# A change to a kernel

A Trainium2 kernel in Tile. Each change is traced through the code before it is run; then its result is given, and at the end why.

## The inputs

From the reference program:

~~~python
D_MODEL = 1024
BATCH = 1
SEQ = 512
DEPTH = 2
HEAD_DIM = 64
DIFF_HEADS = 4
DIFF_VDIM = 2 * HEAD_DIM
SB_HEADS = 8
DIFF_WIDTH = DIFF_HEADS * DIFF_VDIM
SB_WIDTH = SB_HEADS * HEAD_DIM
MIX_WIDTH = DIFF_WIDTH + SB_WIDTH
DIFF_QK = DIFF_HEADS * 2 * HEAD_DIM
SB_QK = SB_HEADS * HEAD_DIM
IN_WIDTH = 2 * DIFF_QK + DIFF_WIDTH + 2 * SB_QK + SB_WIDTH
Q_BLOCK = 128
PEER_HEADS = 8
N_KEYS = 128
N_EXPERTS = N_KEYS * N_KEYS
PEER_TOPK = 16
HALF_Q = 128
QUERY_DIM = 2 * HALF_Q
TOKEN_CHUNK = 128
DEEPNORM_ALPHA = (2.0 * DEPTH) ** 0.25
DEEPNORM_BETA = (8.0 * DEPTH) ** -0.25
LN_EPS = 1e-5
RMS_EPS = 1e-5
kernel_name = "hymba_diff_stickbreak_peer_deepnorm"
_drawn_inputs = setup_inputs
def setup_inputs(seed: int = 0) -> dict:
    key = jax.random.key(seed)
    ks = jax.random.split(key, 16)
    f32 = jnp.float32
    beta = DEEPNORM_BETA
    col_scale = np.concatenate([np.ones(2 * DIFF_QK), np.full(DIFF_WIDTH, beta),
                                np.ones(2 * SB_QK), np.full(SB_WIDTH, beta)]).astype(np.float32)
    x = jax.random.normal(ks[0], (BATCH, SEQ, D_MODEL), f32)
    w_in = jax.random.normal(ks[1], (DEPTH, D_MODEL, IN_WIDTH), f32) * (D_MODEL ** -0.5) * jnp.asarray(col_scale)
    lam_q1 = 0.1 * jax.random.normal(ks[2], (DEPTH, HEAD_DIM), f32)
    lam_k1 = 0.1 * jax.random.normal(ks[3], (DEPTH, HEAD_DIM), f32)
    lam_q2 = 0.1 * jax.random.normal(ks[4], (DEPTH, HEAD_DIM), f32)
    lam_k2 = 0.1 * jax.random.normal(ks[5], (DEPTH, HEAD_DIM), f32)
    subln_g = 1.0 + 0.02 * jax.random.normal(ks[6], (DEPTH, DIFF_VDIM), f32)
    w_o = jax.random.normal(ks[7], (DEPTH, MIX_WIDTH, D_MODEL), f32) * (MIX_WIDTH ** -0.5) * beta
    ln1_g = 1.0 + 0.02 * jax.random.normal(ks[8], (DEPTH, D_MODEL), f32)
    ln1_b = 0.02 * jax.random.normal(ks[9], (DEPTH, D_MODEL), f32)
    w_query = jax.random.normal(ks[10], (DEPTH, D_MODEL, PEER_HEADS * QUERY_DIM), f32) * (D_MODEL ** -0.5)
    sub_keys = jax.random.normal(ks[11], (DEPTH, PEER_HEADS, 2, N_KEYS, HALF_Q), f32) * (HALF_Q ** -0.5)
    expert_u = jax.random.normal(ks[12], (DEPTH, N_EXPERTS, D_MODEL), f32) * (D_MODEL ** -0.5) * beta
    expert_v = jax.random.normal(ks[13], (DEPTH, N_EXPERTS, D_MODEL), f32) * beta
    ln2_g = 1.0 + 0.02 * jax.random.normal(ks[14], (DEPTH, D_MODEL), f32)
    ln2_b = 0.02 * jax.random.normal(ks[15], (DEPTH, D_MODEL), f32)
    return {"x": x, "w_in": w_in, "lam_q1": lam_q1, "lam_k1": lam_k1, "lam_q2": lam_q2,
            "lam_k2": lam_k2, "subln_g": subln_g, "w_o": w_o, "ln1_g": ln1_g, "ln1_b": ln1_b,
            "w_query": w_query, "sub_keys": sub_keys, "expert_u": expert_u, "expert_v": expert_v,
            "ln2_g": ln2_g, "ln2_b": ln2_b}
def setup_inputs(seed=0):
    import zlib
    import numpy as np
    out = dict(_drawn_inputs(seed))
    spreads = {}
    factors = {'lam_q2': 3.183, 'subln_g': 5.009}
    for name, (base, spread) in spreads.items():
        noise = np.random.default_rng([zlib.crc32(name.encode()), seed]).standard_normal(out[name].shape)
        drawn = base * np.exp(spread * noise) if base else spread * noise
        out[name] = __import__('jax').numpy.asarray(drawn.astype(out[name].dtype))
    for name, factor in factors.items():
        out[name] = (out[name] * factor).astype(out[name].dtype)
    return out
~~~

## The kernel

This version passes the check below.

~~~python
import math
from contextlib import ExitStack
import concourse.bass as bass
import concourse.tile as tile
from concourse import mybir
from concourse._compat import with_exitstack
from concourse.masks import make_identity
F32 = mybir.dt.float32
F32R = mybir.dt.float32r
BF16 = mybir.dt.bfloat16
I32 = mybir.dt.int32
U32 = mybir.dt.uint32
AF = mybir.ActivationFunctionType
ALU = mybir.AluOpType
AX = mybir.AxisListType
P = 128
D = 1024
S = 512
DC = D // P
DEPTH = 2
HD = 64
DH = 4
VD = 128
SH = 8
PH = 8
TOPK = 16
NSEL = PH * TOPK
ALPHA = (2.0 * DEPTH) ** 0.25
EPS = 1e-5
NEG = -1.0e30
SCALE = HD ** -0.5
SLOPES = [2.0 ** (-8.0 * (i + 1) / DH) for i in range(DH)]
ROWS = [(0, 1, 16), (1, 1, 8), (2, 1, 5), (3, 1, 4), (4, 1, 3), (5, 3, 2), (8, 8, 1)]
NCAND = sum(n * m for _, n, m in ROWS)
BLK_A = [0, 1]
BLK_B = [2, 3]
EC = 512
NEC = P * P // EC
GT = 32
HH = PH // 2
AHEAD = 7
TOK = [0, 1]
LAG = 2
NT = 4
NTG = len(BLK_B) * P // GT
@with_exitstack
def trunk(ctx: ExitStack, tc: tile.TileContext, x, w_in, lam, subln_g, w_o, ln1, ln2,
          w_query, keysT, u0, u1, v0, v1, ut, vd, out):
    nc = tc.nc
    ur, vr = [u0, u1], [v0, v1]
    const = ctx.enter_context(tc.tile_pool(name="const", bufs=1))
    prm = ctx.enter_context(tc.tile_pool(name="prm", bufs=2))
    stp = ctx.enter_context(tc.tile_pool(name="stp", bufs=4))
    t4p = ctx.enter_context(tc.tile_pool(name="t4p", bufs=18))
    hap = ctx.enter_context(tc.tile_pool(name="hap", bufs=3))
    lnp = ctx.enter_context(tc.tile_pool(name="lnp", bufs=2))
    gat = ctx.enter_context(tc.tile_pool(name="gat", bufs=6))
    d2p = ctx.enter_context(tc.tile_pool(name="d2p", bufs=17))
    sel = ctx.enter_context(tc.tile_pool(name="sel", bufs=2))
    sml = ctx.enter_context(tc.tile_pool(name="sml", bufs=6))
    psp = ctx.enter_context(tc.tile_pool(name="psp", bufs=8, space=bass.MemoryType.PSUM))
    drm = ctx.enter_context(tc.tile_pool(name="drm", bufs=1, space=bass.MemoryType.DRAM))
    def rows(ap, n):
        return bass.AP(tensor=ap.tensor, offset=ap.offset, ap=[[0, P], [1, n]])
    def psum():
        return psp.tile([P, 512], F32, name="ps")
    def st_tile(dt=F32):
        return stp.tile([P, 4, 512], dt, name="st")
    def t4(dt=F32):
        return t4p.tile([P, D], dt, name="t4")
    def a2(dt=F32):
        return d2p.tile([P, 512], dt, name="d2")
    def a2h():
        return d2p.tile([P, 1024], BF16, name="d2")
    def fold(t, k):
        return t.rearrange("p (a b) -> p a b", a=k)
    free = {"PE": 0.0, "DVE": 0.0, "ACT": 0.0, "POOL": 0.0, "DMA": 0.0}
    slack = {"PE": 0.0, "DVE": 0.0, "ACT": 0.0, "POOL": 2.0, "DMA": 10.0}
    done, clock, threads = {}, [0.0], []
    def cost(lat=0.0, **engines):
        return lat, engines
    def pick(**engines):
        eng = min(engines, key=lambda e: free[e] + engines[e])
        free[eng] += engines[eng]
        return eng
    def spawn(gen, lead):
        threads.append({"gen": gen, "lead": lead, "ready": clock[0], "next": None})
    def run_threads():
        def advance(th):
            th["next"] = next(th["gen"], StopIteration)
            if th["next"] is StopIteration:
                threads.remove(th)
        while threads:
            ready = []
            for th in list(threads):
                if th["next"] is None:
                    clock[0] = th["ready"]
                    advance(th)
                while isinstance(th["next"], str) and th["next"] in done:
                    th["ready"] = clock[0] = max(th["ready"], done[th["next"]])
                    advance(th)
                if th["next"] is StopIteration or isinstance(th["next"], str):
                    continue
                start = max([th["ready"]] + [free[e] - slack[e] for e in th["next"][1]])
                ready.append((start, th))
            first = min(t for t, _ in ready) + 5
            start, th = min((x for x in ready if x[0] <= first), key=lambda x: x[1]["ready"] - x[1]["lead"])
            lat, engines = th["next"]
            for e, c in engines.items():
                free[e] = max(free[e], start) + c
            tc.cur_priority = 100000 + int(10 * start)
            th["ready"] = start + (lat or max([c for e, c in engines.items() if e != "DMA"]))
            clock[0] = max([th["ready"]] + [free[e] for e in engines if e != "DMA"])
            advance(th)
    ident = const.tile([P, P], F32, name="ident")
    make_identity(nc, ident)
    ndist = const.tile([P, S], F32, name="ndist")
    nc.gpsimd.iota(ndist, pattern=[[1, S]], base=P - S, channel_multiplier=-1,
                   allow_small_or_imprecise_dtypes=True)
    nc.gpsimd.affine_select(out=ndist, in_=ndist, pattern=[[-1, S]],
                            compare_op=ALU.is_ge, fill=NEG, base=S - P, channel_multiplier=1)
    mask_s = const.tile([P, P], F32, name="mask_s")
    nc.vector.memset(mask_s, 1.0)
    nc.gpsimd.affine_select(out=mask_s, in_=mask_s, pattern=[[-1, P]],
                            compare_op=ALU.is_gt, fill=0.0, base=0, channel_multiplier=1)
    neg_s = const.tile([P, P], F32, name="neg_s")
    nc.vector.memset(neg_s, 0.0)
    nc.gpsimd.affine_select(out=neg_s, in_=neg_s, pattern=[[-1, P]],
                            compare_op=ALU.is_gt, fill=NEG, base=0, channel_multiplier=1)
    one = const.tile([P, 1], F32, name="one")
    nc.vector.memset(one, 1.0)
    iota_c = const.tile([P, NCAND, TOPK], BF16, name="iota_c")
    nc.gpsimd.iota(iota_c, pattern=[[1, NCAND], [0, TOPK]], base=0, channel_multiplier=0,
                   allow_small_or_imprecise_dtypes=True)
    iota_b = const.tile([P, P, NT], BF16, name="iota_b")
    nc.gpsimd.iota(iota_b, pattern=[[1, P], [0, NT]], base=0, channel_multiplier=0,
                   allow_small_or_imprecise_dtypes=True)
    wins = [const.tile([P, 32 * 32], F32, name=f"win{n}") for n in range(2)] if TOK else []
    for w in wins:
        nc.vector.memset(w, 0.0)
    mhalf = const.tile([P, DH], F32, name="mhalf")
    nc.vector.memset(mhalf, -0.5)
    hs = {}
    on_chip = set()
    for b in range(S // P):
        hs[b] = x[b * P:(b + 1) * P, :]
    hdram = {(l, k, b): drm.tile([P, D], F32, name=f"hd{l}{k}{b}")
             for l in range(DEPTH) for k in range(2) for b in BLK_B}
    gdram = [drm.tile([P, NTG, P, GT], F32, name=f"gd{l}") for l in range(DEPTH)]
    def load_h(b):
        if b in on_chip:
            return hs[b]
        t = hap.tile([P, D], F32, name="ha") if b in BLK_A else t4()
        nc.sync.dma_start(t, hs[b])
        if b in BLK_A:
            hs[b] = t
            on_chip.add(b)
        return t
    def transpose8(dst, src):
        for a in range(2):
            pt = psum()
            for c in range(4):
                nc.tensor.transpose(pt[:, c * P:(c + 1) * P], src[:, (4 * a + c) * P:(4 * a + c + 1) * P], ident)
            nc.scalar.copy(dst[:, 4 * a:4 * a + 4, :].rearrange("p c t -> p (c t)"), pt)
    def layer_norm(r, gb, a=""):
        yield cost(lat=3.0, DVE=1.4)
        st = sml.tile([P, 2, 6], F32, name=a + "ln_st", bufs=2)
        for i in range(2):
            nc.vector.bn_stats(out=st[:, i, :], in_=r[:, i * 512:(i + 1) * 512])
        mv = sml.tile([P, 2], F32, name=a + "ln_mv", bufs=2)
        nc.vector.bn_aggr(out=mv, in_=st)
        ve = sml.tile([P, 1], F32, name=a + "ln_ve", bufs=2)
        nc.vector.tensor_scalar_add(ve, mv[:, 1:2], EPS)
        rs = sml.tile([P, 1], F32, name=a + "ln_rs", bufs=2)
        nc.gpsimd.tensor_tensor(rs, ve, mhalf[:, 0:1], op=ALU.pow)
        yield cost(lat=3.2, DVE=2.9)
        nc.vector.tensor_scalar(r, r, mv[:, 0:1], rs, op0=ALU.subtract, op1=ALU.mult)
        nc.vector.tensor_mul(r, r, gb[0])
        nc.vector.tensor_add(r, r, gb[1])
    def ln_params(src, l, pool=None):
        gb = [(pool or lnp).tile([P, D], F32, name="row" if pool else "ln") for _ in range(2)]
        for n in range(2):
            nc.sync.dma_start(gb[n], rows(src[l, n], D))
        return gb
    LP = {}
    def layer_params(l):
        p = {}
        lamt = a2()[:, :4 * HD].rearrange("p (a b) -> p a b", a=4)
        nc.sync.dma_start(lamt.rearrange("p a b -> p (a b)"), rows(lam[l], 4 * HD))
        tmp = a2()
        s2 = sml.tile([P, 2], F32, name="lam_s")
        for i in range(2):
            nc.vector.scalar_tensor_tensor(tmp[:, :HD], lamt[:, 2 * i, :], 1.0, lamt[:, 2 * i + 1, :],
                                           op0=ALU.mult, op1=ALU.mult, accum_out=s2[:, i:i + 1])
        e2 = sml.tile([P, 2], F32, name="lam_e")
        nc.scalar.activation(e2, s2, AF.Exp)
        li = 0.8 - 0.6 * math.exp(-0.3 * l)
        p["nlam"] = prm.tile([P, 1], F32, name="nlam")
        nc.vector.scalar_tensor_tensor(p["nlam"], e2[:, 1:2], -li, e2[:, 0:1],
                                       op0=ALU.add, op1=ALU.subtract)
        p["sub_g"] = prm.tile([P, VD], F32, name="sub_g")
        nc.sync.dma_start(p["sub_g"], rows(subln_g[l], VD))
        nc.vector.tensor_scalar_mul(p["sub_g"], p["sub_g"], 1.0 - li)
        LP[l] = p
    def w_chunk(src, n):
        ts = []
        for a in range(2):
            t = st_tile()
            nc.sync.dma_start(t.rearrange("p c f -> p (c f)"), src[n, a])
            ts.append(t)
        return lambda c, s: ts[c // 4][:, c % 4, s]
    ALL = slice(0, 512)
    KV, SC, HT, HQ = {}, {}, {}, {}
    def pipeline(items, stages, skew, c):
        n = len(items)
        state = [None] * n
        for i in range(n + skew[-1]):
            yield c
            for k, stage in sorted(zip(skew, stages), key=lambda x: -x[0]):
                if 0 <= i - k < n:
                    state[i - k] = stage(items[i - k], state[i - k])
    def attention(l, b, q, mixT):
        kv = (b + 1) * P
        pr = LP[l]
        o_sb = fold(t4()[:, :512], DH)
        def scores(h, _):
            mx = sml.tile([P, 2], F32, name="mx")
            sm = sml.tile([P, 2], F32, name="smx")
            nmx = sml.tile([P, 2], F32, name="nmx")
            if 2 * kv <= 512:
                t = a2()
                t0 = [t[:, :kv], t[:, kv:2 * kv]]
            else:
                t0 = [a2()[:, :kv] for _ in range(2)]
            for m in range(2):
                sc = psum()
                r = slice(m * HD, (m + 1) * HD)
                for sb in range(b + 1):
                    nc.tensor.matmul(sc[:, sb * P:(sb + 1) * P], lhsT=q[r, h, :],
                                     rhs=KV[l, sb][0][r, h, :], start=True, stop=True)
                nc.vector.tensor_tensor_reduce(out=t0[m], in0=sc[:, :kv],
                                               in1=ndist[:, S - kv:], op0=ALU.add, op1=ALU.max,
                                               scale=1.0, scalar=-3.0e38, accum_out=mx[:, m:m + 1])
            nc.vector.tensor_scalar_mul(nmx, mx, -SLOPES[h])
            for m in range(2):
                nc.scalar.activation(t0[m], t0[m], AF.Exp, scale=SLOPES[h], bias=nmx[:, m:m + 1],
                                     accum_out=sm[:, m:m + 1])
            return t0, sm
        def weights(h, st):
            t0, sm = st
            rc = sml.tile([P, 2], F32, name="rc")
            nc.vector.reciprocal(rc, sm)
            nc.vector.tensor_mul(rc[:, 1:2], rc[:, 1:2], pr["nlam"])
            dg = sml.tile([P, 2, P], F32, name="dg", bufs=3)
            for m in range(2):
                nc.vector.tensor_scalar_mul(dg[:, m, :], ident, rc[:, m:m + 1])
            return t0, dg
        def combine(h, st):
            t0, dg = st
            aT = psum()
            for sb in range(b + 1):
                for m in range(2):
                    nc.tensor.matmul(aT[:, sb * P:(sb + 1) * P], lhsT=t0[m][:, sb * P:(sb + 1) * P],
                                     rhs=dg[:, m, :], start=(m == 0), stop=(m == 1))
            nc.scalar.copy(t0[0], aT[:, :kv])
            return t0[0]
        def values(h, aT):
            o_ps = psum()
            for sb in range(b + 1):
                nc.tensor.matmul(o_ps[:, :VD], lhsT=aT[:, sb * P:(sb + 1) * P],
                                 rhs=KV[l, sb][1][:, 0, h * VD:(h + 1) * VD],
                                 start=(sb == 0), stop=(sb == b))
            nc.scalar.copy(o_sb[:, h, :], o_ps[:, :VD])
        per = max(1, 512 // kv)
        def sb_scores(pair, _):
            res = []
            for heads in pair:
                z, e = psum(), a2()
                w = kv * len(heads)
                for i, hd in enumerate(heads):
                    g, j = divmod(hd, 2)
                    r = slice(j * HD, (j + 1) * HD)
                    for sb in range(b + 1):
                        nc.tensor.matmul(z[:, i * kv + sb * P:i * kv + (sb + 1) * P], lhsT=q[r, 4 + g, :],
                                         rhs=KV[l, sb][0][r, 4 + g, :], start=True, stop=True)
                nc.scalar.activation(e[:, :w], z[:, :w], AF.Abs)
                nc.scalar.activation(e[:, :w], e[:, :w], AF.Exp, scale=-1.0)
                res.append((heads, z, e, w))
            return res
        def sb_logs(pair, st):
            for heads, z, e, w in st:
                nc.scalar.activation(e[:, :w], e[:, :w], AF.Ln, bias=1.0)
            return st
        def sb_sums(pair, st):
            for heads, z, e, w in st:
                n = len(heads)
                diag = e[:, :w].rearrange("p (n k) -> p n k", n=n)[:, :, kv - P:]
                nc.vector.scalar_tensor_tensor(e[:, :w], z[:, :w], 0.0, e[:, :w], op0=ALU.max, op1=ALU.add)
                nc.vector.tensor_tensor(diag, diag, mask_s.unsqueeze(1).to_broadcast([P, n, P]), op=ALU.mult)
                for i in range(n):
                    er = e[:, i * kv:(i + 1) * kv][:, ::-1]
                    nc.vector.tensor_tensor_scan(out=er, data0=one.to_broadcast([P, kv]), data1=er,
                                                 initial=0.0, op0=ALU.mult, op1=ALU.add)
                nc.vector.tensor_sub(e[:, :w], z[:, :w], e[:, :w])
                nc.vector.tensor_tensor(diag, diag, neg_s.unsqueeze(1).to_broadcast([P, n, P]), op=ALU.add)
            return st
        def sb_weights(pair, st):
            for heads, z, e, w in st:
                nc.scalar.activation(e[:, :w], e[:, :w], AF.Exp)
            return st
        def sb_turn(pair, st):
            for heads, z, e, w in st:
                wT = psum()
                for c in range(0, w, P):
                    nc.tensor.transpose(wT[:, c:c + P], e[:, c:c + P], ident)
                nc.scalar.copy(e[:, :w], wT[:, :w])
            return st
        def sb_values(pair, st):
            for heads, z, e, w in st:
                oT = psum()
                for i, hd in enumerate(heads):
                    g, j = divmod(hd, 2)
                    for sb in range(b + 1):
                        nc.tensor.matmul(oT[j * HD:(j + 1) * HD, i * P:(i + 1) * P],
                                         lhsT=KV[l, sb][1][:, 1, hd * HD:(hd + 1) * HD],
                                         rhs=e[:, i * kv + sb * P:i * kv + (sb + 1) * P],
                                         start=(sb == 0), stop=(sb == b))
                g, j = divmod(heads[0], 2)
                r = slice(j * HD, (j + 1) * HD)
                nc.scalar.copy(mixT[r, DH + g:DH + g + len(heads), :],
                               oT[r, :len(heads) * P].rearrange("p (n t) -> p n t", t=P))
        f = kv / 512
        for_diff = cost(lat=3.0, PE=(b + 1) * 0.86, DVE=1.2 * f + 0.7, ACT=1.6 * f + 0.6)
        yield from pipeline(list(range(DH)), (scores, weights, combine, values), (0, 1, 2, 3), for_diff)
        done[f"diff {l} {b}"] = clock[0]
        yield f"sb {l} {b}"
        yield cost(lat=4.0, DVE=1.8)
        ss = sml.tile([P, DH], F32, name="ss")
        junk = a2()
        for h in range(DH):
            nc.vector.scalar_tensor_tensor(junk[:, :VD], o_sb[:, h, :], 1.0, o_sb[:, h, :], op0=ALU.mult,
                                           op1=ALU.mult, accum_out=ss[:, h:h + 1])
        nc.vector.tensor_scalar(ss, ss, 1.0 / VD, EPS, op0=ALU.mult, op1=ALU.add)
        rms = sml.tile([P, DH], F32, name="rms")
        nc.gpsimd.tensor_tensor(rms, ss, mhalf, op=ALU.pow)
        units = [list(range(i + j, i + j + 2 * per, 2)) for i in range(0, SH, 2 * per) for j in range(2)]
        g = kv * per / 512
        pairs = [units[i:i + 2] for i in range(0, len(units), 2)]
        n = len(pairs)
        for_sb = cost(lat=4.0, PE=(b + 1) * per * 1.2 * n / (n + 3), DVE=(3.8 * g + per) * n / (n + 3),
                      ACT=(5 * g + 0.6 + 2.6) * n / (n + 3))
        yield from pipeline(pairs, (sb_scores, sb_logs, sb_sums, sb_weights, sb_turn, sb_values),
                            (0, 0, 0, 1, 2, 3) if b == 0 else (0, 0, 1, 2, 2, 3), for_sb)
        yield cost(lat=2.0, DVE=0.8, PE=0.9, ACT=0.5)
        for h in range(DH):
            nc.vector.scalar_tensor_tensor(o_sb[:, h, :], o_sb[:, h, :], rms[:, h:h + 1], pr["sub_g"],
                                           op0=ALU.mult, op1=ALU.mult)
        dT = psum()
        for h in range(DH):
            nc.tensor.transpose(dT[:, h * P:(h + 1) * P], o_sb[:, h, :], ident)
        nc.scalar.copy(mixT[:, 0:DH, :].rearrange("p c t -> p (c t)"), dT)
    def mixer(l, blks, order, tails):
        hq = {}
        for b in blks:
            if l > 0:
                yield f"h {l} {b}"
            yield cost(lat=1.0, PE=1.8, ACT=1.0)
            h = load_h(b)
            hq[b] = [fold(t4(), DC)]
            transpose8(hq[b][0], h)
            KV[l, b] = (fold(t4(), 2 * DH), fold(t4(), 2))
        for n, key in ((1, "dk"), (2, "dv"), (0, "dq"), (4, "sk"), (5, "sv"), (3, "sq")):
            o = int(key[0] == "s")
            for b in blks:
                yield cost(PE=6.9, ACT=0.5, **({"DMA": 5.8} if b == blks[0] else {}))
                if b == blks[0]:
                    w = w_chunk(w_in[l], n)
                hT = hq[b][0]
                if key == "dq":
                    hq[b].append(fold(t4(), DC))
                ps = psum()
                if key[1] == "v":
                    for c in range(DC):
                        nc.tensor.matmul(ps, lhsT=hT[:, c, :], rhs=w(c, ALL),
                                         start=(c == 0), stop=(c == DC - 1))
                    nc.scalar.copy(KV[l, b][1][:, o, :], ps)
                else:
                    for f in range(4):
                        for c in range(DC):
                            nc.tensor.matmul(ps[:, f * P:(f + 1) * P], lhsT=w(c, slice(f * P, (f + 1) * P)),
                                             rhs=hT[:, c, :], start=(c == 0), stop=(c == DC - 1))
                    if key[1] == "k":
                        nc.scalar.copy(KV[l, b][0][:, 4 * o:4 * o + 4, :].rearrange("p a b -> p (a b)"), ps)
                    else:
                        for f in range(4):
                            nc.scalar.activation(hq[b][1][:, 4 * o + f, :], ps[:, f * P:(f + 1) * P], AF.Copy,
                                                 scale=SCALE if o else SCALE / SLOPES[f])
            if key in ("dq", "sq"):
                for b in blks:
                    done[("d %d %d" if o == 0 else "sb %d %d") % (l, b)] = clock[0]
            if key == "dq":
                for b, after in order:
                    spawn(heads(l, b, after, hq[b]), 50.0 if (l, b) == (0, 0) else 4.0)
                for tail in tails:
                    spawn(mixer_out(l, tail, hq), 50.0 if (l, tail[0]) == (0, 0) else 4.0)
    def heads(l, b, after, hq):
        if after:
            yield after
        yield from attention(l, b, hq[1], hq[0])
        done[f"mixed {l} {b}"] = clock[0]
    def mixer_out(l, tail, hq):
        r = {}
        for b in tail:
            yield f"mixed {l} {b}"
        for n in range(2):
            for b in tail:
                yield cost(PE=6.9, DVE=0.6, **({"DMA": 5.8} if b == tail[0] else {}))
                if b == tail[0]:
                    w = w_chunk(w_o[l], n)
                if n == 0:
                    r[b] = load_h(b)
                mo = psum()
                for c in range(DC):
                    nc.tensor.matmul(mo, lhsT=hq[b][0][:, c, :], rhs=w(c, ALL),
                                     start=(c == 0), stop=(c == DC - 1))
                rn = r[b][:, n * 512:(n + 1) * 512]
                nc.vector.scalar_tensor_tensor(rn, rn, ALPHA, mo, op0=ALU.mult, op1=ALU.add)
        gb = ln_params(ln1, l)
        for b in tail:
            yield from layer_norm(r[b], gb)
            yield cost(lat=2.0, PE=1.8, ACT=1.0)
            transpose8(hq[b][0], r[b])
            if b in BLK_B:
                hs[b] = hdram[l, 0, b]
                nc.sync.dma_start(hs[b], r[b])
        for n in range(4):
            for b in tail:
                yield cost(PE=7.8, ACT=1.0, **({"DMA": 6.1} if b == tail[0] else {}))
                if b == tail[0]:
                    w = w_chunk(w_query[l], n)
                    keys = fold(a2(), 4)
                    nc.sync.dma_start(keys, keysT[l, :, 4 * n:4 * n + 4, :])
                if n % 2 == 0:
                    SC.setdefault((l, b), []).append(fold(t4(), 8))
                    if n == 0 and b in BLK_B:
                        spawn(gates(l, b), 6.0)
                ps = psum()
                for f in range(4):
                    for c in range(DC):
                        nc.tensor.matmul(ps[:, f * P:(f + 1) * P], lhsT=w(c, slice(f * P, (f + 1) * P)),
                                         rhs=hq[b][0][:, c, :], start=(c == 0), stop=(c == DC - 1))
                qT = a2()
                nc.scalar.copy(qT, ps)
                sp = psum()
                for f in range(4):
                    nc.tensor.matmul(sp[:, f * P:(f + 1) * P], lhsT=qT[:, f * P:(f + 1) * P], rhs=keys[:, f, :],
                                     start=True, stop=True)
                nc.scalar.copy(SC[l, b][n // 2][:, 4 * (n % 2):4 * (n % 2) + 4, :].rearrange("p a b -> p (a b)"), sp)
                if n % 2:
                    done[f"scores {l} {b} {n // 2}"] = clock[0]
        for b in tail:
            if b in BLK_B:
                HT[b] = hq[b][0]
                xlo, xhi = HQ[b] = [fold(t4(F32R), DC) for _ in range(2)]
                nc.scalar.activation(xhi, hq[b][0], AF.Copy)
                nc.vector.tensor_tensor(xlo, hq[b][0], xhi.bitcast(F32), op=ALU.subtract)
            done[f"scores {l} {b}"] = clock[0]
    def best16(rows, val, pos):
        lo, hi = slice(0, 8), slice(8, 16)
        for s, h, p in rows:
            nc.vector.max(out=val(h, p, lo), in_=s)
        for s, h, p in rows:
            nc.vector.max_index(out=pos(h, p, lo), in_max=val(h, p, lo), in_values=s)
        for s, h, p in rows:
            nc.vector.match_replace(out=s, in_to_replace=val(h, p, lo), in_values=s, imm_value=NEG)
        for s, h, p in rows:
            nc.vector.max(out=val(h, p, hi), in_=s)
        for s, h, p in rows:
            nc.vector.max_index(out=pos(h, p, hi), in_max=val(h, p, hi), in_values=s)
    def select(l, b, half, idf, gate):
        yield f"scores {l} {b} {half}"
        yield "select"
        del done["select"]
        sc = SC[l, b][half]
        tmp = a2()
        tv = tmp[:, 0:128].rearrange("p (h a k) -> p h a k", h=HH, a=2)
        ti = tmp[:, 128:256].rearrange("p (h a k) -> p h a k", h=HH, a=2).bitcast(U32)
        tf = tmp[:, 256:384].rearrange("p (h a k) -> p h a k", h=HH, a=2)
        bv = fold(tmp[:, 384:448], HH)
        bp = fold(tmp[:, 448:512], HH).bitcast(U32)
        yield cost(DVE=0.9 * 2 * HH)
        best16([(sc[:, n, :], n // 2, n % 2) for n in range(2 * HH)],
               lambda h, p, k: tv[:, h, p, k], lambda h, p, k: ti[:, h, p, k])
        yield cost(DVE=2.0)
        nc.vector.tensor_copy(tf, ti)
        nc.vector.tensor_scalar_mul(tf[:, :, 0, :], tf[:, :, 0, :], 128.0)
        cand = a2()
        cs, ci = (fold(cand[:, n * 256:n * 256 + HH * NCAND], HH) for n in range(2))
        for t, o in ((tv, cs), (tf, ci)):
            at = 0
            for a, n, m in ROWS:
                nc.vector.tensor_tensor(
                    o[:, :, at:at + n * m].rearrange("p h (n m) -> p h n m", m=m),
                    t[:, :, 0, a:a + n].unsqueeze(3).to_broadcast([P, HH, n, m]),
                    t[:, :, 1, 0:m].unsqueeze(2).to_broadcast([P, HH, n, m]), op=ALU.add)
                at += n * m
        yield cost(DVE=0.6 * HH)
        pf = sel.tile([P, HH, TOPK], BF16, name="pf")
        best16([(cs[:, h, :], h, 0) for h in range(HH)], lambda h, p, k: bv[:, h, k], lambda h, p, k: bp[:, h, k])
        nc.vector.tensor_copy(pf, bp)
        prod = []
        for h in range(HH + 1):
            yield cost(DVE=1.35, POOL=1.9)
            if h < HH:
                eq = a2h()[:, :NCAND * TOPK].rearrange("p (n k) -> p n k", k=TOPK)
                nc.vector.tensor_tensor(eq, iota_c, pf[:, h, :].unsqueeze(1).to_broadcast([P, NCAND, TOPK]),
                                        op=ALU.is_equal)
                pr = t4()[:, :NCAND * TOPK].rearrange("p (n k) -> p n k", k=TOPK)
                nc.gpsimd.tensor_tensor(pr, eq, ci[:, h, :].unsqueeze(2).to_broadcast([P, NCAND, TOPK]),
                                        op=ALU.mult)
                prod.append(pr)
            if h > 0:
                nc.vector.tensor_reduce(out=idf[:, half * HH + h - 1, :], in_=prod[h - 1].rearrange("p n k -> p k n"),
                                        axis=AX.X, op=ALU.add)
        yield cost(DVE=0.6, ACT=0.2)
        gt = gate[:, half * HH:(half + 1) * HH, :]
        nc.vector.tensor_tensor(gt, bv, bv[:, :, 0:1].to_broadcast([P, HH, TOPK]), op=ALU.subtract)
        nc.scalar.activation(gt, gt, AF.Exp)
        gs = sel.tile([P, HH], F32, name="gs")
        nc.vector.tensor_reduce(out=gs, in_=gt, axis=AX.X, op=ALU.add)
        nc.vector.reciprocal(gs, gs)
        nc.vector.tensor_tensor(gt, gt, gs.unsqueeze(2).to_broadcast([P, HH, TOPK]), op=ALU.mult)
        done["select"] = clock[0]
    def selected():
        return (sel.tile([P, PH, TOPK], F32, name="idf"), sel.tile([P, PH, TOPK], F32, name="gate"))
    def indices(l, b):
        yield f"scores {l} {b} 0"
        idf, gate = selected()
        idx = [sel.tile([P, NSEL // 2], I32, name=f"idx{n}") for n in range(2)]
        picks[l, b] = (idx, gate)
        for half in range(2):
            yield from select(l, b, half, idf, gate)
            nc.vector.tensor_copy(idx[half], idf[:, half * HH:(half + 1) * HH, :].rearrange("p h k -> p (h k)"))
            done[f"idx {l} {b} {half}"] = clock[0]
        if b in TOK:
            yield cost(lat=1.5, PE=0.2, DVE=0.4)
            pt = psum()
            nc.tensor.transpose(pt[:, :P], idf.rearrange("p h k -> p (h k)"), ident)
            idxT = sel.tile([P, P], I32, name="idxT")
            nc.vector.tensor_copy(idxT, pt[:, :P])
            picks[l, b] = (idx, gate, idxT)
    def token_products(src, idxT, c, y):
        ct = psum()
        nc.tensor.transpose(ct[:, :P], c, ident)
        cT = a2()[:, :P]
        nc.scalar.copy(cT, ct[:, :P])
        H = 32
        for s in range(2):
            for q in range(2):
                nc.scalar.copy(wins[q].rearrange("p (i z) -> p i z", z=H)[:, :, H - 1],
                               cT[:, (2 * s + q) * H:(2 * s + q + 1) * H])
            ps = psum()
            todo = []
            def products(i, rows):
                at = (H - 1) * i + H - 1
                def quarter(q, a):
                    o = H * (2 * a + q)
                    return nc.tensor.matmul(ps[o:o + H, :], lhsT=wins[q][:, at:at + H],
                                            rhs=rows[q][:, a * 512:(a + 1) * 512],
                                            start=(i == 0), stop=(i == H - 1))
                with tc.high_priority(offset=90000):
                    first = quarter(1, 0)
                    with tc.issue_after(first.ins):
                        for q, a in ((1, 1), (0, 0), (0, 1)):
                            quarter(q, a)
            for i in range(H):
                yield cost(lat=2.2, PE=0.95, POOL=2.08, DMA=2.92)
                rows = []
                for q in range(2):
                    g = gat.tile([P, D], F32, name="row")
                    t = (2 * s + q) * H + i
                    nc.gpsimd.indirect_dma_start(out=g, out_offset=None, in_=src,
                                                 in_offset=bass.IndirectOffsetOnAxis(ap=idxT[:, t:t + 1], axis=0))
                    rows.append(g)
                todo.append((i, rows))
                if len(todo) > LAG:
                    products(*todo.pop(0))
            for x in todo:
                products(*x)
            yield cost(lat=3.0, ACT=0.6)
            o = a2()
            nc.scalar.copy(o, ps)
            for a in range(2):
                nc.sync.dma_start(y[64 * s:64 * s + 64, a * 512:(a + 1) * 512], o[64 * a:64 * a + 64, :])
    def gathers(l, b):
        yield f"turn {l} {b}"
        yield f"idx {l} {b} 0"
        idx, gate = picks[l, b][:2]
        h1 = hs[b]
        c = sel.tile([P, NSEL], F32, name="c")
        def pace(dve):
            return cost(lat=2.2, DVE=dve, POOL=1.04, DMA=1.46)
        def row(src, s):
            g = gat.tile([P, D], F32, name="row")
            nc.gpsimd.indirect_dma_start(out=g, out_offset=None, in_=src,
                                         in_offset=bass.IndirectOffsetOnAxis(
                                             ap=idx[s // (NSEL // 2)][:, s % (NSEL // 2):s % (NSEL // 2) + 1], axis=0))
            return g
        for s in range(NSEL):
            if s == NSEL // 2:
                yield f"idx {l} {b} 1"
            yield pace(1.14)
            g = row(ur[l], s)
            nc.vector.scalar_tensor_tensor(g, g, 1.0, h1, op0=ALU.mult, op1=ALU.mult, accum_out=c[:, s:s + 1])
        yield cost(lat=2.0, DVE=0.2, ACT=1.6)
        nc.scalar.activation(c, c, AF.Gelu)
        nc.vector.tensor_mul(c, c, gate.rearrange("p h k -> p (h k)"))
        y = hap.tile([P, D], F32, name="ha")
        if b in TOK:
            yield from token_products(vr[l], picks[l, b][2], c, y)
        else:
            for s in range(NSEL):
                yield pace(1.2)
                g = row(vr[l], s)
                if s == 0:
                    nc.vector.tensor_scalar_mul(y, g, c[:, s:s + 1])
                else:
                    nc.vector.scalar_tensor_tensor(y, g, c[:, s:s + 1], y, op0=ALU.mult, op1=ALU.add)
        b2 = (l, b + 1) if b + 1 in BLK_A else (l + 1, BLK_A[0])
        done["turn %d %d" % b2] = clock[0]
        gb = ln_params(ln2, l, gat)
        yield cost(lat=1.5, DVE=1.2)
        nc.vector.scalar_tensor_tensor(y, h1, ALPHA, y, op0=ALU.mult, op1=ALU.add)
        yield from layer_norm(y, gb, "a")
        hs[b] = y
        done[f"h {l + 1} {b}"] = clock[0]
        if l == DEPTH - 1:
            nc.sync.dma_start(out[b * P:(b + 1) * P, :], y)
    def gates(l, b):
        yield f"scores {l} {b} 0"
        yield "gates"
        del done["gates"]
        idf, gate = selected()
        for half in range(2):
            yield from select(l, b, half, idf, gate)
        idf, gate = (t.rearrange("p h k -> p (h k)") for t in (idf, gate))
        yield cost(lat=3.0, DVE=2.0, PE=0.7)
        ii = a2(I32)[:, :2 * NSEL].rearrange("p (a k) -> p a k", a=2)
        nc.vector.tensor_copy(ii[:, 1, :], idf)
        nc.vector.tensor_single_scalar(ii[:, 0, :], ii[:, 1, :], 7, op=ALU.arith_shift_right)
        nc.vector.tensor_single_scalar(ii[:, 1, :], ii[:, 1, :], 127, op=ALU.bitwise_and)
        fi = a2()[:, :2 * NSEL].rearrange("p (a k) -> p a k", a=2)
        nc.vector.tensor_copy(fi, ii)
        pt = psum()
        for n, src in enumerate((fi[:, 0, :], fi[:, 1, :], gate)):
            nc.tensor.transpose(pt[:, n * P:(n + 1) * P], src, ident)
        t0, t1 = a2(), a2()
        gp, ij = fold(t0[:, :3 * P], 3), fold(t0[:, 3 * P:].bitcast(BF16), 2)
        ijf, gb = fold(t1[:, :2 * P], 2), fold(t1[:, 2 * P:2 * P + 3 * P // 2].bitcast(BF16), 3)
        nc.vector.tensor_copy(ij.rearrange("p a t -> p (a t)"), pt[:, 0:2 * P])
        nc.scalar.copy(ijf.rearrange("p a t -> p (a t)"), pt[:, 0:2 * P])
        nc.vector.tensor_copy(gp[:, 0, :], pt[:, 2 * P:3 * P])
        for k in range(3):
            nc.vector.tensor_copy(gb[:, k, :], gp[:, k, :])
            if k < 2:
                nc.vector.tensor_sub(gp[:, k + 1, :], gp[:, k, :], gb[:, k, :])
                nc.vector.tensor_copy(gp[:, k, :], gb[:, k, :])
        shp = [P, P, NT]
        def hots(tg, t0):
            t = tg * GT + t0
            hot = a2h().rearrange("p (a j t) -> p a j t", a=2, t=NT)
            for n in range(2):
                if pick(ACT=1.7, DVE=0.34) == "ACT":
                    for k in range(NT):
                        nc.scalar.activation(hot[:, n, :, k], iota_b[:, :, k], AF.Abs, scale=-1.0,
                                             bias=ijf[:, n, t + k:t + k + 1])
                    nc.scalar.activation(hot[:, n], hot[:, n], AF.Relu, scale=-1.0, bias=1.0)
                else:
                    nc.vector.tensor_tensor(hot[:, n], iota_b, ij[:, n, t:t + NT].unsqueeze(1).to_broadcast(shp),
                                            op=ALU.is_equal)
            w01 = a2h().rearrange("p (a j t) -> p a j t", a=2, t=NT)
            w2 = a2h()[:, :P * NT].rearrange("p (j t) -> p j t", t=NT)
            ws = (w01[:, 0], w01[:, 1], w2)
            for k, w in enumerate(ws):
                eng = pick(ACT=1.2, POOL=1.0, DVE=0.34)
                if eng == "ACT":
                    for n in range(NT):
                        nc.scalar.activation(w[:, :, n], hot[:, 0, :, n], AF.Copy, scale=gp[:, k, t + n:t + n + 1])
                else:
                    (nc.gpsimd if eng == "POOL" else nc.vector).tensor_tensor(
                        w, hot[:, 0], gb[:, k, t:t + NT].unsqueeze(1).to_broadcast(shp), op=ALU.mult)
            return hot, ws
        stg = {}
        def products(tg, t0, hot, ws):
            if t0 == 0:
                stg[tg] = [fold(st_tile().rearrange("p c f -> p (c f)"), 64) for _ in range(2)]
            ps = psum()
            for n in range(NT):
                for k, w in enumerate(ws):
                    nc.tensor.matmul(ps[:, n * P:(n + 1) * P], lhsT=hot[:, 1, :, n], rhs=w[:, :, n],
                                     start=(k == 0), stop=(k == 2))
            ps = fold(ps, NT)
            for a in range(2):
                nc.scalar.copy(stg[tg][a][:, :, t0:t0 + NT].rearrange("p i t -> p t i"),
                               ps[:, :, a * 64:(a + 1) * 64])
            if t0 + NT == GT:
                for a in range(2):
                    nc.sync.dma_start(gdram[l][:, BLK_B.index(b) * (P // GT) + tg, a * 64:(a + 1) * 64, :],
                                      stg[tg][a])
        todo = []
        for t in range(0, P, NT):
            yield cost(lat=0.7, ACT=0.55, PE=0.8)
            todo.append((t // GT, t % GT, *hots(t // GT, t % GT)))
            if len(todo) > 1:
                products(*todo.pop(0))
        products(*todo.pop(0))
        done[f"gates {l} {b}"] = done["gates"] = clock[0]
    def split(raw):
        for q in range(2):
            part = raw[:, 2 * q:2 * q + 2, :]
            hi, lo = (fold(t4(F32R), 2) for _ in range(2))
            nc.scalar.activation(hi, part, AF.Copy)
            eng = pick(POOL=2.8, DVE=1.2)
            (nc.gpsimd if eng == "POOL" else nc.vector).tensor_tensor(
                lo, part, hi.bitcast(F32), op=ALU.subtract)
            yield q, hi, lo
    def dense(l):
        for b in BLK_B:
            yield f"scores {l} {b}"
        ag, Sp = {}, {}
        def first(ec):
            native = ec < AHEAD
            for a in range(2):
                if native:
                    yield cost(PE=6.9, DMA=2.92)
                else:
                    yield cost(PE=5.25, ACT=1.9, DMA=2.92)
                if a == 0:
                    ap = {b: psum() for b in BLK_B}
                raw = st_tile()
                nc.sync.dma_start(raw.rearrange("p c f -> p (c f)"), ut[l, ec, a])
                if native:
                    for b in BLK_B:
                        for c in range(4):
                            d = a * 4 + c
                            nc.tensor.matmul(ap[b], lhsT=HT[b][:, d, :], rhs=raw[:, c, :],
                                             start=(d == 0), stop=(d == DC - 1))
                    continue
                for q, hi, lo in split(raw):
                    for b in BLK_B:
                        for c in range(2):
                            d = a * 4 + q * 2 + c
                            xlo, xhi = (t[:, d, :] for t in HQ[b])
                            nc.tensor.matmul(ap[b], lhsT=xhi, rhs=hi[:, c, :], start=(d == 0), stop=False)
                            nc.tensor.matmul(ap[b], lhsT=xhi, rhs=lo[:, c, :], start=False, stop=False)
                            nc.tensor.matmul(ap[b], lhsT=xlo, rhs=hi[:, c, :], start=False, stop=(d == DC - 1))
            ag[ec] = fold(t4(), 2)
            for n, b in enumerate(BLK_B):
                nc.scalar.activation(ag[ec][:, n, :], ap[b], AF.Gelu)
        def weigh(ec):
            yield cost(PE=1.8, DVE=2.4, ACT=2.0, DMA=1.5)
            g = t4().rearrange("p (g i t) -> p g i t", g=NTG, t=GT)
            nc.sync.dma_start(g, gdram[l][:, :, ec * (EC // P):(ec + 1) * (EC // P), :])
            for n, b in enumerate(BLK_B):
                s = ag[ec][:, n, :]
                tp = psum()
                for i in range(EC // P):
                    nc.tensor.transpose(tp[:, i * P:(i + 1) * P], s[:, i * P:(i + 1) * P], ident)
                k = P // GT
                v4 = lambda t: t.rearrange("p (i g t) -> p i g t", i=EC // P, g=k)
                nc.vector.tensor_tensor(v4(s), v4(tp), g[:, n * k:(n + 1) * k].rearrange("p g i t -> p i g t"),
                                        op=ALU.mult)
                shi, slo = a2(F32R), a2(F32R)
                nc.scalar.activation(shi, s, AF.Copy)
                nc.vector.tensor_tensor(slo, s, shi.bitcast(F32), op=ALU.subtract)
                Sp[ec, b] = (shi, slo)
        def second(ec):
            for a in range(2):
                yield cost(PE=5.25, ACT=1.9, DMA=2.92)
                raw = st_tile()
                nc.sync.dma_start(raw.rearrange("p c f -> p (c f)"), vd[l, ec * 2 + a])
                for q, hi, lo in split(raw):
                    i = a * 2 + q
                    start, stop = ec == 0 and i == 0, ec == NEC - 1 and i == 3
                    for b in BLK_B:
                        shi, slo = (t[:, i * P:(i + 1) * P] for t in Sp[ec, b])
                        for n in range(2):
                            nc.tensor.matmul(y[b][n], lhsT=shi, rhs=hi[:, n, :], start=start, stop=False)
                            nc.tensor.matmul(y[b][n], lhsT=shi, rhs=lo[:, n, :], start=False, stop=False)
                        for n in range(2):
                            nc.tensor.matmul(y[b][n], lhsT=slo, rhs=hi[:, n, :], start=False, stop=stop)
        ahead = max(AHEAD, 1)
        for ec in range(ahead):
            yield from first(ec)
        for b in BLK_B:
            yield f"gates {l} {b}"
        y = {b: [psum() for _ in range(2)] for b in BLK_B}
        yield from weigh(0)
        for ec in range(NEC):
            if ahead < NEC and ahead < ec + 3:
                yield from first(ahead)
                ahead += 1
            if ec + 1 < NEC:
                yield from weigh(ec + 1)
            yield from second(ec)
        gb = ln_params(ln2, l)
        rs = {}
        for b in BLK_B:
            yield cost(lat=1.5, DVE=1.2)
            r = rs[b] = load_h(b)
            for n in range(2):
                rn = r[:, n * 512:(n + 1) * 512]
                nc.vector.scalar_tensor_tensor(rn, rn, ALPHA, y[b][n], op0=ALU.mult, op1=ALU.add)
        for b in BLK_B:
            yield from layer_norm(rs[b], gb)
            hs[b] = hdram[l, 1, b] if l < DEPTH - 1 else out[b * P:(b + 1) * P, :]
            nc.sync.dma_start(hs[b], rs[b])
            done[f"h {l + 1} {b}"] = clock[0]
    def rest():
        for l in range(DEPTH):
            yield f"sb {l} 0"
            yield from mixer(l, [1, 2, 3], [(2, None), (3, f"diff {l} 2"), (1, f"diff {l} 3")], [[2], [3, 1]])
            yield from dense(l)
    def early(l, b):
        yield from mixer(l, [b], [(b, None)], [[b]])
    for l in range(DEPTH):
        layer_params(l)
    done["turn 0 0"] = done["select"] = done["gates"] = 0.0
    picks = {}
    for l in range(DEPTH):
        spawn(early(l, 0), 50.0 if l == 0 else 20.0)
        for b in BLK_A:
            spawn(indices(l, b), 0.0)
            spawn(gathers(l, b), 0.0)
    spawn(rest(), 3.0)
    run_threads()
def kernel(**inputs):
    import numpy as np
    import concourse.bacc as bacc
    from concourse.bass_utils import run_bass_kernel_spmd as run
    i = {k: np.asarray(v) for k, v in inputs.items()}
    L = DEPTH
    def chunks(w):
        n = w.shape[-1] // 512
        w = w.reshape(L, 2, 4, P, n, 512).transpose(0, 4, 1, 3, 2, 5)
        return np.ascontiguousarray(w).reshape(L, n, 2, P, 2048)
    ut = i["expert_u"].reshape(L, NEC, EC, 2, 4, P).transpose(0, 1, 3, 5, 4, 2)
    vd = i["expert_v"].reshape(L, P // 2, 2, P, D).transpose(0, 1, 3, 2, 4)
    arrays = {
        "x": np.ascontiguousarray(i["x"].reshape(S, D)),
        "w_in": chunks(i["w_in"]),
        "lam": np.stack([i["lam_q1"], i["lam_k1"], i["lam_q2"], i["lam_k2"]], axis=1),
        "subln_g": np.ascontiguousarray(i["subln_g"]),
        "w_o": chunks(i["w_o"]),
        "ln1": np.stack([i["ln1_g"], i["ln1_b"]], axis=1),
        "ln2": np.stack([i["ln2_g"], i["ln2_b"]], axis=1),
        "w_query": chunks(i["w_query"]),
        "keysT": np.ascontiguousarray(i["sub_keys"].reshape(L, 2 * PH, P, P).transpose(0, 3, 1, 2)),
        "u0": np.ascontiguousarray(i["expert_u"][0]),
        "u1": np.ascontiguousarray(i["expert_u"][1]),
        "v0": np.ascontiguousarray(i["expert_v"][0]),
        "v1": np.ascontiguousarray(i["expert_v"][1]),
        "ut": np.ascontiguousarray(ut).reshape(L, NEC, 2, P, 2048),
        "vd": np.ascontiguousarray(vd).reshape(L, P // 2, P, 2048),
    }
    nc = bacc.Bacc("TRN2", target_bir_lowering=False, num_devices=1)
    args = [nc.dram_tensor(n, a.shape, mybir.dt.from_np(a.dtype), kind="ExternalInput").ap()
            for n, a in arrays.items()]
    args.append(nc.dram_tensor("out", (S, D), F32, kind="ExternalOutput").ap())
    with tile.TileContext(nc, schedule_with_timeline_sim=True) as tc:
        trunk(tc, *args)
    r = run(nc, [arrays], core_ids=[0])
    return r.results[0]["out"].reshape(1, S, D)
~~~

## The check

Each version is built for the chip and then run in the instruction-level simulator with its race detector on. The run must end, and the outputs must be finite and agree with the reference within bounds. A version can fail by a data race, a semaphore race, a deadlock, NaN or inf, wrong values, a read of memory that it has not written, or a refusal by the build. The simulator fills memory that was never written with NaN and refuses most reads of bytes that still belong to an earlier tile. Tile gives a tile its slot at its first write; tiles of one tag take their slots in the order in which the code first writes them, while other ready work may be reordered; a deadlock over slots is found when the kernel is built.

## Change 1, to the kernel above

~~~diff
--- before.py
+++ after.py
@@ -39,7 +39,7 @@
 GT = 32
 HH = PH // 2
 AHEAD = 7
-TOK = [0, 1]
+TOK = [0]
 LAG = 2
 NT = 4
 NTG = len(BLK_B) * P // GT
@@ -568,11 +568,10 @@
                     return nc.tensor.matmul(ps[o:o + H, :], lhsT=wins[q][:, at:at + H],
                                             rhs=rows[q][:, a * 512:(a + 1) * 512],
                                             start=(i == 0), stop=(i == H - 1))
-                with tc.high_priority(offset=90000):
-                    first = quarter(1, 0)
-                    with tc.issue_after(first.ins):
-                        for q, a in ((1, 1), (0, 0), (0, 1)):
-                            quarter(q, a)
+                first = quarter(1, 0)
+                with tc.high_priority(offset=90000), tc.issue_after(first.ins):
+                    for q, a in ((1, 1), (0, 0), (0, 1)):
+                        quarter(q, a)
             for i in range(H):
                 yield cost(lat=2.2, PE=0.95, POOL=2.08, DMA=2.92)
                 rows = []
@@ -831,7 +830,7 @@
         spawn(early(l, 0), 50.0 if l == 0 else 20.0)
         for b in BLK_A:
             spawn(indices(l, b), 0.0)
-            spawn(gathers(l, b), 0.0)
+            spawn(gathers(l, b), 4.0)
     spawn(rest(), 3.0)
     run_threads()
 def kernel(**inputs):
~~~

### Trace

1. The hunks, in order.
- Hunk 1: `TOK = [0, 1]` becomes `[0]`. It touches `wins`, the `if b in TOK:` tail of `indices` (one PSUM tile `pt`, tag `idxT`), and the branch in `gathers` that fills `y` (tag `ha`, rows of tag `row`).
- Hunk 2: `first = quarter(1, 0)` leaves the `high_priority` block. The other three matmuls keep it, and keep `issue_after`. It touches one PSUM tile `ps`, `wins`, `rows`.
- Hunk 3: the lead of the `gathers` threads goes from 0.0 to 4.0. It touches the tracing order of all threads, hence the first-write order in tags `row`, `ha`, `c`, `d2`, `ps`, `t4`.

2. Hunk 1, names. `wins` is built `if TOK`, and `[0]` is non-empty, so both tiles exist. For b = 1, `picks[l, 1]` stays `(idx, gate)`. `gathers` reads `picks[l, b][:2]`, and `picks[l, b][2]` only under `if b in TOK`. No index error for block 1.

3. Hunk 1, the `else` branch, which the passing version never reached: there both blocks of `BLK_A` were in `TOK`. `row(vr[l], s)` gathers with `idx[s // 64][:, s % 64]`; s = 0 is `idx[0][:, 0]`, s = 64 is `idx[1][:, 0]`, s = 127 is `idx[1][:, 63]`. Both halves are written by `tensor_copy(idx[half], ...)`, and the u loop already passed `yield f"idx {l} {b} 1"` at s = 64. `vr[l]` is `v0` or `v1`, [16384, 1024] F32, the same shape as `ur[l]`. Partition p is token p and receives row `idx[p, s]`.

4. Values. s = 0: `tensor_scalar_mul(y, g, c[:, 0:1])` writes all [128, 1024] of `y`, so no unwritten byte is read. s = 1..127: `scalar_tensor_tensor(y, g, c[:, s:s + 1], y, mult, add)` gives y += g * c[s]. `c` is gelu times `gate` flattened `(h k)`; column s of `c` came from `row(ur[l], s)`, so columns and rows pair up. The sum over 128 experts equals what `token_products` forms. All operands are SBUF, F32, start partition 0, on VectorE, so both tensor inputs and the pointer scalar share a start partition. The read-after-write on `y` between consecutive VectorE instructions is a dependency that Tile tracks through the tile.

5. Slots of `row` (6). Each `g` has one reader, which needs `c` and the previous `y`; slots free in order. After s = 127, `ln_params(ln2, l, gat)` takes two `row` slots until the layer norm ends, and "turn" lets the next `gathers` trace. That leaves 4 slots for rows, each released by one VectorE instruction needing `h1`. For (1, 0), `h1` is the tile of block 0's `y` from layer 0, which `mixer_out` of layer 1 has rewritten in place earlier. No cycle here.

6. Slots of `ha` (3). First writes: h0 (`load_h(0)`), h1 (`load_h(1)`), y00, y01, y10, y11. Does y01 find a slot at s = 0? Live are h1 and y00; h0's last reader is `scalar_tensor_tensor(y, h1, ALPHA, y, ...)` in `gathers(0, 0)`. That line follows "turn 0 1" by one yield, whereas y01 is first written after 128 u rows, so h0 is released: slot 3 is free. For y10: live y00 and y01; h1's last reader lies one yield after "turn 1 0", again more than 128 trips earlier. For y11: y00's last reader is the same line in `gathers(1, 0)`. The first write of `y` for block 1 moves about 32 trips earlier than the old DMA at the end of s = 0, still behind the release. The count stays at 3.

7. Tags `idx0`, `idx1` (bufs 2 each). Block 1's `idx` now lives until s = 127 of its v loop. Allocation order per tag is 00, 01, 10, 11. idx(1,0) needs idx(0,0) released: its readers end with block 0's u loop, before "h 1 0". idx(1,1) needs idx(0,1) released: `indices(1, 1)` waits on "scores 1 1 0", which follows "h 1 1", set at the end of `gathers(0, 1)`. The longer life is covered by that key. `idxT` is now allocated twice in total, within 2 slots. `c` (bufs 2) for block 1 is last read at s = 127, before the next turn's `c`.

8. Hunk 2, accumulation. With H = 32, `o = H * (2 * a + q)`: (1,0) writes partitions 32-63, (1,1) 96-127, (0,0) 0-31, (0,1) 64-95, each 512 fp32, one bank. The Trainium skill, PSUM — Partial Sum Buffer, states that a first matmul clears the written bits over the bank only in the quadrants it writes, and that groups in different quadrants are independent. So `start=(i == 0)` of one quarter cannot clear another, in any order of the four. Its warning concerns different row tiles; all four have `lhsT` on partitions 0-127, so they are column tiles.

9. Can the changed priority put trip i + 1 of a quarter ahead of trip i? Successive trips of one quarter write the same region `ps[o:o + 32]`, a write-after-write dependency that Tile records whatever the priority, and the Trainium skill, TensorE: Matmul & The Clock Gate, states that matmuls start and finish in program order. Trip 0 with `start` comes first, trip 31 with `stop` last. `first.ins` is still defined before `issue_after`; that edge points backward in trace order, so it adds no cycle of dependencies. `first` now carries `tc.cur_priority`, which can only delay it. `nc.scalar.copy(o, ps)` depends on all 128 matmuls. `rows` with LAG = 2: trip 2 holds rows 0, 1, 2, six slots, and `products(0)` is traced before trip 3 allocates.

10. Hunk 3. `lead` enters only `x[1]["ready"] - x[1]["lead"]`, choosing among threads within 5 of the earliest start. Can `ready` be empty while threads remain? `gathers(0, 1)` still sets "turn 1 0" and "h 1 1" on the `else` path, since both lines follow the branch. Each key that a thread sets is set in the `advance` that follows its cost step, after which all threads are checked again; the key structure is the old one.

11. Shared pools under the new interleaving: `t4` (18), `d2` (17), `ps` (8), `st` (4). Block 1 no longer holds a `ps` bank for 32 trips, nor `cT` and `o` in `d2`, so demand from `gathers` falls. But the `else` loop books DVE=1.2 per trip for 128 trips, and shifts when `select`, `gates`, `dense` and `mixer` overlap. `dense` holds up to 6 banks across a yield (`y` 4, `ap` 2), and `tp` within one step; block 0's `token_products` holds one more, and of these only `tp` is released by a reader traced in the same step. The sb pipeline holds several `z` banks across yields. `dense(l)` and the attention of blocks 1-3 run in sequence in `rest`, but `early(1, 0)` attention can overlap `dense(0)`. The peak of `ps` and `t4` depends on the modelled clock over hundreds of steps and cannot be formed by hand.

12. Weighing. No fault certain on every schedule was found: names, indices, values and the small pools close in steps 2 to 9. The riskiest new access is the first write of block 1's `y`, closed by `tensor_scalar_mul(y, g, c[:, s:s + 1])` at s = 0 and by the release of the third `ha` slot. The open risk is a slot deadlock at build from the altered tracing order in `ps`, `t4` or `d2`, possible but not shown. The forecast is a pass.

Verdict before the run: it passes the check (chance of passing: 70 in 100).

### Result

The version passed the check. It also gave the right result on a Trainium2 chip.

## Why change 1 passed

A near version deadlocked:

~~~text
DeadlockException: Deadlock detected!
Tile ln_16958 (needed by I-16960, InstDMACopy from kernel.py::183) is waiting for a slot of tag 'ln' (without tag= or offset=, a tile's tag is its name) of pool 'lnp' (bufs=2); all of that tag's slots are held by ln_15491, ln_15492.
Tile st_5813 (needed by I-5814, InstDMACopy from kernel.py::209) is waiting for a slot of tag 'st' (without tag= or offset=, a tile's tag is its name) of pool 'stp' (bufs=4); all of that tag's slots are held by st_5419, st_5420, st_5743, st_5745.
If the tiles on a line above must be live at the same time, raise bufs= for their tag or give some of them another tag.
[cut]
~~~

From that version to this one:

~~~diff
--- before.py
+++ after.py
@@ -831,5 +831,5 @@
         for b in BLK_A:
             spawn(indices(l, b), 0.0)
-            spawn(gathers(l, b), 30.0)
+            spawn(gathers(l, b), 4.0)
     spawn(rest(), 3.0)
     run_threads()
~~~

The weakest place was the trace order that `run_threads` produces. `lead` enters the key `x[1]["ready"] - x[1]["lead"]`, so it decides which thread writes its tiles first, and tiles of one tag are first written in the order the code writes them (the check's stated rule). The printed code holds one `done` key per shared resource only for "select", "gates" and "turn"; it has none for `lnp` (bufs=2) or `stp` (bufs=4). Each `ln_params` call on `lnp` takes both `ln` slots and keeps them across the yields of `layer_norm`; each `w_chunk` takes two `st` slots across the blocks of a chunk. Several threads use both tags.

The line that keeps this version right is `spawn(gathers(l, b), 4.0)`. With 30.0, the only difference, the build reported ln_16958 waiting behind ln_15491 and ln_15492, and st_5813 waiting behind st_5419, st_5420, st_5743 and st_5745. Those ids lie far apart, so the message, which is cut, likely lists tiles stuck along or behind a cycle; it does not name the closing pair. The blamed DMAs stand unchanged in the passing kernel, protected by the interleaving alone. The value paths hold by code: `tensor_scalar_mul(y, g, c[:, s:s + 1])` writes all of `y` at s == 0. The chip run also gave the right result.

The trace in hindsight. Steps 2 to 9 closed names, values and the small pools; step 11 left the deciding risk, slot deadlock from the new trace order, uncounted, so the pass rested partly on a guess.

Step 6 holds in "about 32 trips earlier": the old first write of `y` followed 32 trips of the token loop, and the new one falls on trip 0 of the `else` loop; its slot count of 3 stands. Step 11 is wrong in saying that the attention of blocks 1-3 runs in `rest`: `mixer` spawns it as `heads` threads, and it precedes `dense(l)` only through the "mixed" and "scores" keys. Step 12 listed `ps`, `t4`, `d2` as the exposed tags; the near version stuck on `ln` and `st`, and the trace never examined `lnp`. The build settles that doubt for lead 4.0 only, not for other leads.

To carry over. When a change alters a thread's `lead` or `cost` in a kernel whose trace order comes from a modelled clock, list every tag with few slots that several threads hold across a `yield` (here, among others, `ln` with 2, `st` with 4) and check which have no `done` key guarding them.
